# A change to a kernel

A Trainium2 kernel in Tile. Each change is traced through the code before it is run; then its result is given, and at the end why.

## The inputs

From the reference program:

~~~python
D_MODEL = 1024
BATCH = 1
SEQ = 512
DEPTH = 2
GRID_W = 64
CTX_LEN = 256
N_MIXERS = 2
N_ATTN_LAYERS = (DEPTH + 1) // 2
N_SSM_LAYERS = DEPTH // 2
EPS = 1e-6
HEAD_DIM = 64
N_HEADS = D_MODEL // HEAD_DIM
N_KV_HEADS = N_HEADS // 4
Q_PER_KV = N_HEADS // N_KV_HEADS
Q_DIM = N_HEADS * HEAD_DIM
QKV_DIM = (N_HEADS + 2 * N_KV_HEADS) * HEAD_DIM
WINDOW = 128
BLOCK = 128
ROPE_FREQS = HEAD_DIM // 4
ROPE_BASE = 10000.0
D_INNER = 2 * D_MODEL
SSM_HEAD_DIM = 64
SSM_HEADS = D_INNER // SSM_HEAD_DIM
SSM_GROUPS = 8
HEADS_PER_GROUP = SSM_HEADS // SSM_GROUPS
D_STATE = 128
D_CONV = 3
CHUNK = 128
CONV_DIM = D_INNER + 2 * SSM_GROUPS * D_STATE
IN_PROJ_DIM = D_INNER + CONV_DIM + 2 * SSM_HEADS
D_FF = ((8 * D_MODEL // 3 + 255) // 256) * 256
kernel_name = "hybrid_swa_ssd_diffusion_trunk"
F32 = jnp.float32
_drawn_inputs = setup_inputs
def setup_inputs(seed: int = 0) -> dict:
    key = jax.random.key(seed)
    ks = jax.random.split(key, 24)
    nrm = lambda k, shape, s: jax.random.normal(k, shape, F32) * s
    dt_init = jnp.exp(jax.random.uniform(ks[16], (N_SSM_LAYERS, 2, SSM_HEADS), F32,
                                         minval=math.log(1e-3), maxval=math.log(1e-1)))
    return {
        "x": nrm(ks[0], (BATCH, SEQ, D_MODEL), 1.0),
        "c": nrm(ks[1], (BATCH, D_MODEL), 1.0),
        "ctx": nrm(ks[2], (BATCH, CTX_LEN, D_MODEL), 1.0),
        "c_ctx": nrm(ks[3], (D_MODEL,), 1.0),
        "ada_w": nrm(ks[4], (DEPTH, D_MODEL, 6 * D_MODEL), 0.5 * D_MODEL ** -0.5),
        "ada_b": nrm(ks[5], (DEPTH, 6 * D_MODEL), 0.01),
        "norm_mix_g": 1.0 + nrm(ks[6], (DEPTH, D_MODEL), 0.05),
        "norm_ffn_g": 1.0 + nrm(ks[7], (DEPTH, D_MODEL), 0.05),
        "attn_w_qkv": nrm(ks[8], (N_ATTN_LAYERS, D_MODEL, QKV_DIM), D_MODEL ** -0.5),
        "attn_w_o": nrm(ks[9], (N_ATTN_LAYERS, Q_DIM, D_MODEL), Q_DIM ** -0.5),
        "attn_sinks": nrm(ks[10], (N_ATTN_LAYERS, N_HEADS), 1.0),
        "ssm_w_in": nrm(ks[11], (N_SSM_LAYERS, D_MODEL, IN_PROJ_DIM), D_MODEL ** -0.5),
        "ssm_conv_w": nrm(ks[12], (N_SSM_LAYERS, D_CONV, CONV_DIM), D_CONV ** -0.5),
        "ssm_conv_b": nrm(ks[13], (N_SSM_LAYERS, CONV_DIM), 0.01),
        "ssm_dt_bias": dt_init + jnp.log(-jnp.expm1(-dt_init)),
        "ssm_A_log": jnp.log(jax.random.uniform(ks[14], (N_SSM_LAYERS, 2, SSM_HEADS), F32, minval=1.0, maxval=16.0)),
        "ssm_D": 1.0 + nrm(ks[15], (N_SSM_LAYERS, SSM_HEADS), 0.1),
        "ssm_norm_g": 1.0 + nrm(ks[17], (N_SSM_LAYERS, D_INNER), 0.05),
        "ssm_w_out": nrm(ks[18], (N_SSM_LAYERS, D_INNER, D_MODEL), D_INNER ** -0.5),
        "ffn_w_gate": nrm(ks[19], (DEPTH, D_MODEL, D_FF), D_MODEL ** -0.5),
        "ffn_w_up": nrm(ks[20], (DEPTH, D_MODEL, D_FF), D_MODEL ** -0.5),
        "ffn_w_down": nrm(ks[21], (DEPTH, D_FF, D_MODEL), D_FF ** -0.5),
        "final_norm_g": 1.0 + nrm(ks[22], (D_MODEL,), 0.05),
    }
def setup_inputs(seed=0):
    import zlib
    import numpy as np
    out = dict(_drawn_inputs(seed))
    spreads = {}
    factors = {'ada_b': 3.406,
     'norm_mix_g': 2.797,
     'attn_sinks': 64.0,
     'ssm_conv_b': 8.0,
     'ssm_D': 44.944,
     'ssm_norm_g': 3.928}
    for name, (base, spread) in spreads.items():
        noise = np.random.default_rng([zlib.crc32(name.encode()), seed]).standard_normal(out[name].shape)
        drawn = base * np.exp(spread * noise) if base else spread * noise
        out[name] = __import__('jax').numpy.asarray(drawn.astype(out[name].dtype))
    for name, factor in factors.items():
        out[name] = (out[name] * factor).astype(out[name].dtype)
    return out
~~~

## The kernel

This version passes the check below. Parts that the changes do not touch are left out, as marked.

~~~python
from contextlib import ExitStack
import numpy as np
import concourse.bass as bass
import concourse.tile as tile
from concourse import mybir
from concourse._compat import with_exitstack
F32 = mybir.dt.float32
F32R = mybir.dt.float32r
AF = mybir.ActivationFunctionType
ALU = mybir.AluOpType
AX = mybir.AxisListType
PSUM = bass.MemoryType.PSUM
P = 128
D = 1024
KT = D // P
L = 512
NL = L // P
C = 256
NC_ = C // P
NT = NL + NC_
# ... lines 21 to 26 left out
def shape_consts():
    p = np.arange(P)[:, None]
    f = np.arange(P)[None, :]
    ident = (p == f).astype(np.float32)
# ... lines 31 to 47 left out
        self.nc, self.raw, self.pools = nc, raw, []
# ... lines 49 to 54 left out
        t = self.raw.tile([P, 1024], F32, tag="raw", name=f"raw{self.n}")
# ... lines 56 to 105 left out
def kernel_body(ctx: ExitStack, tc: tile.TileContext, x, c, ctx_in, c_ctx, ada_w, ada_b,
# ... lines 107 to 111 left out
    cp = ctx.enter_context(tc.tile_pool(name="cp", bufs=1))
    raw = ctx.enter_context(tc.tile_pool(name="raw", bufs=4))
    w1 = ctx.enter_context(tc.tile_pool(name="w1", bufs=4, reuse_waits="tile"))
    small = ctx.enter_context(tc.tile_pool(name="small", bufs=4))
    dram = ctx.enter_context(tc.tile_pool(name="dram", bufs=1, space=bass.MemoryType.DRAM))
# ... lines 117 to 119 left out
    w2 = es_w.enter_context(tc.tile_pool(name="w2", bufs=4, reuse_waits="tile"))
# ... lines 121 to 126 left out
    ident = cp.tile([P, P], F32, name="ident")
# ... lines 128 to 134 left out
    a_neg = cp.tile([P, 64], F32, name="a_neg")
# ... lines 136 to 140 left out
    pt = es_k.enter_context(tc.tile_pool(name="ptK", bufs=1, space=PSUM, reuse_waits="tile"))
    pk = es_k.enter_context(tc.tile_pool(name="pkA", bufs=6, space=PSUM, reuse_waits="tile"))
    with tc.tile_pool(name="init", bufs=1) as ip:
# ... lines 144 to 161 left out
        tp = pk.tile([P, 512], F32, tag="kv", name="tpA")
# ... lines 163 to 178 left out
    def ada_steps(layer, ja, jb, ch, pp, slots=None):
        nm = f"{layer}_{ja}_{ch}"
        slots = slots or [(raw, "raw")]
# ... lines 182 to 200 left out
        tp = ps
# ... lines 202 to 205 left out
        for i, j in enumerate((ja, jb)):
# ... lines 207 to 214 left out
            if j in (2, 5) and ch == 3:
# ... lines 216 to 218 left out
                rows = sb[0:16, i * P:(i + 1) * P]
# ... lines 220 to 271 left out
    hp = es_o.enter_context(tc.tile_pool(name="hA", bufs=NT, reuse_waits="tile"))
# ... lines 273 to 280 left out
        def tile(self, shape, dt, tag=None, name=None, bufs=None):
            return self.pool.tile(shape, dt, tag=self.tag, name=name, **self.kw)
# ... lines 283 to 307 left out
        for ta, tb_ in pairs:
# ... lines 309 to 353 left out
    def rope(ps, t, nh, name):
# ... lines 355 to 361 left out
        for s in range(2):
            nc.vector.tensor_tensor(out=v4(t2[:, :n])[:, :, :, s, :], in0=v4(ps[:, :n])[:, :, :, 1 - s, :],
                                    in1=sv[:, :, s, :].unsqueeze(1).broadcast_to([P, nh, 2, 16]), op=ALU.mult)
        nc.gpsimd.tensor_tensor(out=t1[:, :n], in0=t1[:, :n], in1=t2[:, :n], op=ALU.add)
# ... lines 366 to 368 left out
    kth = atp.tile([P, 4, L + C], F32R, name="kth")
    ktl = atp.tile([P, 4, L + C], F32R, name="ktl")
    vt = [None] * NT
    kk_of = {}
    def kv_evac(t):
        ps = kvp[t]
        vt[t] = atp.tile([P, 4, 64], F32, name=f"v_{t}")
        nc.scalar.copy(out=vt[t], in_=ps[:, 256:512].rearrange("p (g d) -> p g d", g=4))
        kf = rope(ps, t, 4, f"k{t}") if t < NL else ps[:, 0:256]
        kf = kf.rearrange("p (g d) -> p g d", g=4).unsqueeze(2).broadcast_to([P, 4, 2, 64])
        kk = kk_of[t] = late.tile([P, 2, 4, 2, 64], F32R, tag="pr", name=f"kk_{t}", bufs=6)
        nc.scalar.copy(out=kk[:, 0], in_=kf)
        nc.vector.tensor_tensor(out=kk[:, 1], in0=kf, in1=kk[:, 0].bitcast(F32), op=ALU.subtract)
    def k_turn(t, pools):
        k0 = (t - NL) * P if t >= NL else C + t * P
        for i, dst in enumerate((kth, ktl)):
            tp = pools[i].tile([P, 512], F32R, tag="t", name=f"ktp_{t}_{i}")
            for g in range(4):
                nc.tensor.transpose(tp[:, g * P:(g + 1) * P], kk_of[t][:, i, g], identr)
            nc.scalar.copy(out=dst[:, :, k0:k0 + P], in_=tp.rearrange("p (g k) -> p g k", g=4).bitcast(F32))
    qT, qhl, qps = {}, {}, {}
    def q_gemm(w, k, pool):
        t, b = work[w]
        if k == 0:
            qps[w] = pool.tile([P, 512], F32, tag="g", name=f"q_{t}_{b}")
# ... lines 394 to 396 left out
    def q_evac(w):
# ... lines 398 to 402 left out
        nc.scalar.copy(out=q[:, :, 0, :], in_=qf)
        nc.vector.tensor_tensor(out=q[:, :, 1, :], in0=qf, in1=q[:, :, 0, :].bitcast(F32), op=ALU.subtract)
    def q_turn(w, i):
# ... lines 406 to 408 left out
        tp = pt.tile([P, 512], F32R, tag="t", name=f"qtp_{t}_{b}_{i}")
        for r in range(4):
            nc.tensor.transpose(tp[:, r * P:(r + 1) * P], qhl[w][:, 4 * i + r], identr)
        nc.scalar.copy(out=qT[t, b][:, 4 * i:4 * i + 4, :], in_=tp.rearrange("p (g k) -> p g k", g=4).bitcast(F32))
# ... lines 413 to 431 left out
    pt = es_a.enter_context(tc.tile_pool(name="ptA", bufs=3, space=PSUM, reuse_waits="tile"))
# ... lines 433 to 435 left out
    oh, ol = [None] * NT, [None] * NT
# ... lines 437 to 439 left out
    def scores(t, b, h0, nh):
# ... lines 441 to 449 left out
        if t >= NL:
            S = psS.tile([P, 1024], F32, tag="S", name=f"S_{nm}")
            for r in range(nh):
                for i, kk in enumerate((kth, ktl)):
                    nc.tensor.matmul(S[:, r * C:(r + 1) * C], lhsT=q[:, h0 + r, :], rhs=kk[:, g, 0:C], start=i == 0, stop=i == 1)
            sv = S.rearrange("p (r n) -> p r n", r=nh)
            nc.vector.tensor_reduce(out=mx, in_=sv, axis=AX.X, op=ALU.max)
            nc.scalar.copy(out=pr[:, :, :n], in_=sv)
            yield
        for r in range(nh if t < NL else 0):
            S = psS.tile([P, 1024], F32, tag="S", name=f"S_{nm}_{r}")
            pv = pr[:, r, :n]
            for i, kk in enumerate((kth, ktl)):
                nc.tensor.matmul(S[:, 256:512], lhsT=q[:, h0 + r, :], rhs=kk[:, g, 0:C], start=i == 0, stop=i == 1)
                nc.tensor.matmul(S[:, 512:512 + n - C], lhsT=q[:, h0 + r, :],
                                 rhs=kk[:, g, C + k_lo * P:C + (k_hi + 1) * P], start=i == 0, stop=i == 1)
# ... lines 466 to 470 left out
            nc.vector.tensor_tensor_reduce(out=pv, in0=sv, in1=mk, scale=1.0, scalar=-3e38,
                                           op0=ALU.add, op1=ALU.max, accum_out=mx[:, r:r + 1])
            if r == 0:
                yield
# ... lines 475 to 477 left out
        yield
    def weights(t, b, h0, nh):
# ... lines 480 to 484 left out
        for r in range(nh):
            pv = pr[:, r, :n + 1]
            nc.scalar.activation(out=pv, in_=pv, func=AF.Exp, bias=neg[:, r:r + 1], scale=0.125, accum_out=den[:, r:r + 1])
        nc.vector.reciprocal(out=rin, in_=den)
# ... lines 489 to 492 left out
    def evac(dst, src):
        nc.scalar.copy(out=dst, in_=src)
    def values(t, b, h0, nh):
# ... lines 496 to 501 left out
        def turn(k0):
            kts = keys[k0:k0 + 4 // nh]
            m = w * len(kts)
            tp = pt.tile([P, 512], F32, tag="t", name=f"ptp_{nm}_{k0}")
            for a in range(len(kts)):
                for r in range(nh):
                    nc.tensor.transpose(tp[:, a * w + r * P:a * w + (r + 1) * P], pr[:, r, (k0 + a) * P:(k0 + a + 1) * P], ident)
            ph = late.tile([P, 512], F32, tag="ph", name=f"ph_{nm}_{k0}", bufs=3)
            evac(ph[:, :m], tp[:, :m])
            turned.append(ph)
        def use(k0):
# ... lines 513 to 519 left out
            for a, kt in enumerate(keys[k0:k0 + 4 // nh]):
# ... lines 521 to 524 left out
            if k0 + 4 // nh >= len(keys) and (h0 + nh) % 4 == 0:
                pov = po.pop((t, g))[:, 0:2 * P].rearrange("p (a q) -> p a q", a=2)
                nc.scalar.copy(out=oh[t][:, 2 * g:2 * g + 2, :], in_=pov)
# ... lines 528 to 532 left out
    for w, (t, b) in enumerate(work):
# ... lines 534 to 553 left out
    def filler(i, share):
        need = max([(p_ + 1) / (f_[0] - i) if f_[0] > i else 99 for p_, f_ in enumerate(fill)] or [0])
        owed[0] += need * share
        while owed[0] >= 0.5:
            k_ = next((k for k, f_ in enumerate(fill) if f_[1] <= i), None)
# ... lines 559 to 584 left out
    for i, u in enumerate(seq):
# ... lines 586 to 616 left out
    pools["nrm"] = es_n.enter_context(tc.tile_pool(name="nrm0", bufs=2, side="right", reuse_waits="tile"))
    es_b = ExitStack()
    tb = es_b.enter_context(tc.tile_pool(name="tB", bufs=2, reuse_waits="tile"))
    pm = ctx.enter_context(tc.tile_pool(name="pm", bufs=2, space=PSUM, reuse_waits="tile"))
    psum = {k: PP(pm, k) for k in "abcd"}
    x_mid = dram.tile([NT, P, D], F32, name="x_mid")
    def h_tiles(name, ctx_too=True):
        hr, hc = pools["hr"], pools["hc"]
        r = [hr.tile([P, KT, L], F32R, tag="lat_hi", name=f"{name}_lh"), hr.tile([P, KT, L], F32R, tag="lat_lo", name=f"{name}_ll")]
        if ctx_too:
            r += [hc.tile([P, KT, C], F32R, tag="ctx_hi", name=f"{name}_ch"), hc.tile([P, KT, C], F32R, tag="ctx_lo", name=f"{name}_cl")]
# ... lines 628 to 640 left out
    def add_gated(xt, ps, gate, hf, tmp, name):
# ... lines 642 to 644 left out
        nc.gpsimd.tensor_tensor(out=xt[:, sl], in0=xt[:, sl], in1=g, op=ALU.add)
    class Blocks:
# ... lines 647 to 655 left out
        def put(self, j, ks, src):
            hi, lo = [x_[:, ks] for x_ in self.f[j]]
            nc.scalar.copy(out=hi, in_=src)
            nc.vector.tensor_tensor(out=lo, in0=src, in1=hi.bitcast(F32), op=ALU.subtract)
        def factors(self, more, tmp):
# ... lines 661 to 663 left out
            for i in range(2):
                ks = slice(2 * i, 2 * i + 2)
                b11, b12, b21, b22 = tmp[i], *tmp[2:]
                for e, (t_, b) in enumerate(((b11, q[0, 0]), (b12, q[0, 1]), (b22, q[1, 1]), (b21, q[1, 0]))):
                    eng = nc.gpsimd if e < 2 else nc.vector
                    eng.tensor_tensor(out=t_, in0=b[0][:, ks].bitcast(F32), in1=b[1][:, ks].bitcast(F32), op=ALU.add)
# ... lines 670 to 684 left out
    for t, hf in [(t, hf) for t in (4, 0, 1, 5) for hf in range(2)] + [(t, hf) for hf in range(2) for t in (2, 3)]:
# ... lines 686 to 689 left out
        ps = psum["ab"[hf]].tile([P, 512], F32, name=f"wo_{t}_{hf}")
# ... lines 691 to 704 left out
    w2 = es_w.enter_context(tc.tile_pool(name="w2f", bufs=2, reuse_waits="tile"))
    W.pools = [w1, w1, w2]
    W.at = 2
    slots = [(raw, "raw"), (raw, "raw"), (w1, "whi"), (w2, "wlo")]
    def ffn(layer, h, extra, acc, xt, gate, es, sections, order, between, up_done, finish, mid):
# ... lines 710 to 712 left out
        bufs = 2 + max(sections)
# ... lines 714 to 718 left out
        def parts(a, m):
            r = pair(F32R, m)
            for (ah, al), (_, u_) in zip(r, a):
                nc.scalar.copy(out=ah, in_=u_)
                (nc.vector if (layer, m) in ((0, 18), (1, 20)) else nc.gpsimd).tensor_tensor(out=al, in0=u_, in1=ah.bitcast(F32), op=ALU.subtract)
            return r
        def up_first():
            a = pair(F32, "f0")
            us = [[[x_.rearrange("p (k n) -> p k n", k=KT) for x_ in W.split(src(w, m))] for w in (ffn_gate, ffn_up)] for m in range(2)]
            for e in range(8):
                y_, x_, i = e // 4, e // 2 % 2, e % 2
                ps = psum["ad"[e % 2]].tile([P, 512], F32, name=f"p_{layer}_{y_}_{x_}_{i}")[:, 0:nh]
                wh, wl = us[x_][i]
# ... lines 732 to 738 left out
                g_, u_ = [t_[:, q[y_]] for t_ in a[x_]]
# ... lines 740 to 746 left out
        def up_strassen(m):
# ... lines 748 to 750 left out
            for e, (i, j) in enumerate(seq):
                (c11, c12), (c21, c22) = [[a[x_][i][:, s_] for s_ in q] for x_ in range(2)]
                ps = psum["ac"[e % 2]].tile([P, 512], F32, name=f"p_{layer}_{m}_{i}_{j}")[:, 0:nh]
# ... lines 754 to 758 left out
                if j == 1:
                    nc.scalar.copy(out=c12, in_=ps)
                for to, other in {1: (), 2: ((c11, c12),), 6: ((c12, c12),), 7: ((c21, c12),), 5: ((c12, c12), (c22, c21)), 3: ((c12, c12),),
                                  4: ((c21, c21),)}[j]:
                    nc.vector.tensor_tensor(out=to, in0=ps, in1=other, op=ALU.add)
            for x_, (g_, u_) in enumerate(a):
                nc.scalar.activation(out=g_, in_=g_, func=AF.Silu)
                (nc.vector if x_ else nc.gpsimd).tensor_tensor(out=u_, in0=u_, in1=g_, op=ALU.mult)
            return parts(a, m)
        m0 = 0
        for si, size in enumerate(sections):
# ... lines 770 to 777 left out
            wd = [W.split(ffn_down[layer][m * P:(m + 1) * P, :].unsqueeze(1)) for m in ms]
# ... lines 779 to 782 left out
            def down(t, hf, i0, i1):
                if i0 == 0:
                    pd[t, hf] = psum["bd"[hf]].tile([P, 512], F32, name=f"pd_{layer}_{si}_{t}_{hf}")
# ... lines 786 to 792 left out
            for t, hf in groups:
# ... lines 794 to 798 left out
                elif si == 0:
                    nc.scalar.copy(out=acc[t][:, sl], in_=ps)
                else:
                    nc.vector.tensor_tensor(out=acc[t][:, sl], in0=ps, in1=acc[t][:, sl], op=ALU.add)
# ... lines 803 to 806 left out
    for t in range(NT):
# ... lines 808 to 811 left out
    def ada_between(m):
        if m == 4:
            G2.extend(load_gate(0, 5, 2))
        if m == 18:
            for e, t in enumerate((4, 5, 0, 1, 2, 3)):
                r = raw.tile([P, D], F32, tag="raw", name=f"xr_{t}")
                nc.sync.dma_start(out=r, in_=x_mid[t])
                nc.gpsimd.tensor_tensor(out=xt[t], in0=xt[t], in1=G2[0 if t < NL else 1], op=ALU.mult)
                nc.vector.tensor_tensor(out=xt[t], in0=xt[t], in1=r, op=ALU.add)
        if m in [1,3,5,7,9,11,13,15,17,19] and chunks:
            ada_chunk(*chunks.pop(0), psum["d"], slots)
# ... lines 823 to 834 left out
    def up_done():
        es_t.close()
        es_q.close()
        pools["hr"] = ctx.enter_context(tc.tile_pool(name="hR", bufs=1, side="right", reuse_waits="tile"))
        pools["gt"] = ctx.enter_context(tc.tile_pool(name="gt", bufs=2, side="right", reuse_waits="tile"))
        pools["hc"] = es_h.enter_context(tc.tile_pool(name="hC", bufs=1, side="right", reuse_waits="tile"))
        pools["nrm"] = es_n1.enter_context(tc.tile_pool(name="nrm", bufs=2, side="right", reuse_waits="tile"))
        es_m[0] = on_pe()
    es_h, es_n1 = ExitStack(), ExitStack()
    hD = []
    def first_norm(t, hf, ps, tf):
# ... lines 846 to 848 left out
        if not hD:
            hD.extend(h_tiles("hD"))
        turn_oldest(keep=1)
        for k_ in LA[t]:
            if k_ == "n":
                steps.append(ada_steps(*chunks.pop(0), psum["d"], slots))
# ... lines 855 to 857 left out
        norm_later(xt[t], 0 if t < NL else 1, 1, 0, h_slice(hD, t), f"l1_{t}")
# ... lines 859 to 870 left out
    ENGINES = [mybir.EngineType.PE, mybir.EngineType.DVE, mybir.EngineType.Activation, mybir.EngineType.Pool, mybir.EngineType.SP]
    sc = es_s.enter_context(tc.tile_pool(name="sc", bufs=1, reuse_waits="tile"))
    y_mid = dram.tile([NL, P, DIN], F32, name="y_mid")
    scst = sc.tile([P, 5 * P], F32, name="scst")
    nc.scalar.dma_start(out=scst, in_=ssm_c)
    tri = [scst[:, i * P:(i + 1) * P] for i in range(5)]
    dskip = sc.tile([P, 32], F32, name="dskip")
    nc.scalar.dma_start(out=dskip, in_=ssm_D[0].partition_broadcast(P))
    dtb = sc.tile([64, 1], F32, name="dtb")
    nc.scalar.dma_start(out=dtb, in_=dt_bias[0].rearrange("d h -> (d h)").unsqueeze(1))
    dt = sc.tile([P, NT, 64], F32, name="dt")
    cum = sc.tile([P, NL, 64], F32, name="cum")
    ecum = sc.tile([P, NL, 64], F32, name="ecum")
    dtw = sc.tile([P, NT, 64], F32, name="dtw")
    dec = sc.tile([P, NL, 64], F32, name="dec")
    cum_rows = dram.tile([2, 32, L], F32, name="cum_rows")
    sp = es_s.enter_context(tc.tile_pool(name="sp", bufs=2, reuse_waits="tile"))
    def dt_steps():
        r_ = W.load(w_in[0][:, 6144:6208].rearrange("(k p) n -> p k n", p=P))[:, 0:512]
        yield
        wh, wl = [sp.tile([P, 512], F32R, tag="w", name=f"dt_w{i}") for i in range(2)]
        nc.scalar.copy(out=wh, in_=r_)
        nc.vector.tensor_tensor(out=wl, in0=r_, in1=wh.bitcast(F32), op=ALU.subtract)
        ta = sp.tile([P, 2048], F32, tag="H", name="dt_a", bufs=1)
        tb_ = sp.tile([P, 1024], F32, tag="y", name="dt_b", bufs=1)
        m = NT * 64
# ... lines 897 to 932 stand in the diff
        for d in range(2):
# ... lines 934 to 952 stand in the diff
            cs_ = slice(32 * d, 32 * d + 32)
            nc.tensor.matmul(pev[:, 0:NL, cs_], lhsT=tri[2 + d], rhs=da[:, 0:NL, cs_], start=True, stop=True)
            for u in range(2):
                t = NL + u
                far = u == d
# ... lines 958 to 964 stand in the diff
            self.ap, self.k = ap, k
        def load(self):
            self.raw = W.load(self.ap)
        def hi(self):
            W.at += W.at % 2
            self.h, self.l = W.slot(), W.slot()
            nc.scalar.copy(out=self.h, in_=self.raw)
        def lo(self):
            nc.vector.tensor_tensor(out=self.l, in0=self.raw, in1=self.h.bitcast(F32), op=ALU.subtract)
            self.h, self.l = [x_.rearrange("p (k n) -> p k n", k=self.k) for x_ in (self.h, self.l)]
    banks = {"ac": "ab", "bd": "d"}
    turn_of = {"ac": 0, "bd": 0}
    def bank(kind, name):
        turn_of[kind] += 1
        tags = banks[kind]
        return psum[tags[turn_of[kind] % len(tags)]].tile([P, 512], F32, name=name)
    def group(g):
        r, st, steps = {}, {}, {}
        def new(name, shape, **kw):
            r[name] = sp.tile(shape, F32, tag=name, name=f"{name}_{g}", **kw)
        def step(name):
            def add(f):
                steps[name] = f
                return f
            return add
# ... lines 990 to 1002 left out
        def product(n, unit, ctx_part, f, dst, rows):
            w = C if ctx_part else L
            hs = hD[2:4] if ctx_part else hD[0:2]
            u_ = units[unit]
            def piece(i):
                if i == 0:
                    st["p" + n] = bank("ac", f"p{n}_{g}")
                for k in (range(4 * i, 4 * i + 4) if ctx_part else range(2 * i, 2 * i + 2)):
                    mm3(st["p" + n][:, :w], u_.h[:, k, :], u_.l[:, k, :], hs[0][:, k, :], hs[1][:, k, :], k == 0, k == KT - 1)
# ... lines 1012 to 1014 left out
            def _():
                st["f" + n] = dst()
                nc.scalar.activation(out=st["f" + n], in_=st["p" + n][:, :w], func=AF.Identity, bias=conv_bias[:, f:f + 1],
                                     scale=conv_taps[1][:, f:f + 1])
            @step(f"T1_{n}")
            def _():
                o = st["f" + n]
                nc.vector.scalar_tensor_tensor(out=o[:, 1:w], in0=st["p" + n][:, 0:w - 1], scalar=conv_taps[0][:, f:f + 1], in1=o[:, 1:w],
                                               op0=ALU.mult, op1=ALU.add)
            @step(f"T2_{n}")
            def _():
                o = st["f" + n]
                nc.vector.scalar_tensor_tensor(out=o[:, 0:w - 1], in0=st["p" + n][:, 1:w], scalar=conv_taps[2][:, f:f + 1], in1=o[:, 0:w - 1],
                                               op0=ALU.mult, op1=ALU.add)
# ... lines 1029 to 1031 left out
            if rows is None:
                return
            @step(f"t_{n}")
            def _():
                st["t" + n] = bank("bd", f"t{n}_{g}")
                for t in range(w // P):
                    nc.tensor.transpose(st["t" + n][:, t * P:(t + 1) * P], st["f" + n][:, t * P:(t + 1) * P], ident)
            @step(f"e_{n}")
            def _():
                nc.scalar.copy(out=rows(), in_=st["t" + n][:, 0:w].rearrange("p (t f) -> p t f", f=P))
        for i in range(2):
            cols = slice(i * P, (i + 1) * P)
            product(f"x{i}", f"x{i}", False, 2 * g + i, lambda i=i: sp.tile([P, L], F32, tag="xf", name=f"xf_{g}_{i}"),
                    lambda cols=cols: xt()[:, :, cols])
            product(f"k{i}", f"x{i}", True, 2 * g + i, lambda i=i: sp.tile([P, C], F32, tag="xcf", name=f"xcf_{g}_{i}", bufs=3),
                    lambda cols=cols: xc()[:, :, cols])
        product("b", "b", False, 16 + g, lambda: get("B", [P, L]), lambda: get("bt", [P, NL, P]))
        product("bc", "b", True, 16 + g, lambda: sp.tile([P, C], F32, tag="xcf", name=f"bcf_{g}", bufs=3), lambda: get("bc", [P, NC_, P]))
        product("c", "c", False, 24 + g, lambda: get("C", [P, L]), None)
        def z_piece(t, i):
            if i == 0:
                st["z", t] = bank("ac", f"pz_{g}_{t}")
            hh_, hl_ = h_slice(hD, t)
# ... lines 1055 to 1061 left out
        def bc64(ap):
            return ap.unsqueeze(2).broadcast_to([P, 4, 64])
# ... lines 1064 to 1066 left out
        def _():
            ps = st["cb"] = bank("bd", f"cb_ps_{g}")
            for t in range(NL):
                nc.tensor.matmul(ps[:, t * P:(t + 1) * P], lhsT=r["B"][:, t * P:(t + 1) * P], rhs=r["C"][:, t * P:(t + 1) * P],
                                 start=True, stop=True)
        def masked(d):
            r[f"cb{d}"] = sp.tile([P, NL, P], F32, tag=f"cb{d}", name=f"cb_{g}_{d}", bufs=1)
            nc.vector.tensor_tensor(out=r[f"cb{d}"], in0=st["cb"].rearrange("p (t i) -> p t i", t=NL),
                                    in1=tri[d].unsqueeze(1).broadcast_to([P, NL, P]), op=ALU.mult)
        def head(h):
            col = 4 * g + h
            hs = slice(h * 64, h * 64 + 64)
            @step(f"R_{h}")
            def _():
                st["R", h] = sp.tile([P, 2, NL, P], F32, tag="R", name=f"R_{g}_{h}", bufs=RB)
                nc.sync.dma_start(out=st["R", h].rearrange("p d t i -> p d (t i)"), in_=cum_rows[:, col, :].partition_broadcast(P))
            @step(f"SU_{h}")
            def _():
                e = st["R", h][:, 0]
                nc.vector.tensor_tensor(out=e, in0=e, in1=cum[:, :, col:col + 1].broadcast_to([P, NL, P]), op=ALU.subtract)
            @step(f"ST_{h}")
            def _():
                R = st["R", h]
                for t in range(NL):
                    nc.vector.scalar_tensor_tensor(out=R[:, 0, t, :], in0=R[:, 1, t, :], scalar=cum[:, t, 32 + col:33 + col], in1=R[:, 0, t, :],
                                                   op0=ALU.subtract, op1=ALU.min)
            @step(f"X_{h}")
            def _():
                e = st["R", h][:, 0]
                nc.scalar.activation(out=e, in_=e, func=AF.Exp)
            @step(f"WM_{h}")
            def _():
                st["w", h] = sp.tile([P, NL, P], F32, tag="w", name=f"w_{g}_{h}")
                nc.gpsimd.tensor_tensor(out=st["w", h], in0=r["cb0"], in1=dt[:, 0:NL, col:col + 1].broadcast_to([P, NL, P]), op=ALU.mult)
            @step(f"WS_{h}")
            def _():
                w = st["w", h]
                for t in range(NL):
                    nc.vector.scalar_tensor_tensor(out=w[:, t, :], in0=r["cb1"][:, t, :], scalar=dt[:, t, 32 + col:33 + col],
                                                   in1=w[:, t, :], op0=ALU.mult, op1=ALU.add)
# ... lines 1107 to 1110 left out
            def _():
                py = st["py", h] = bank("bd", f"py_{g}_{h}")[:, 0:256].rearrange("p (t f) -> p t f", t=NL)
                for t in range(NL):
                    nc.tensor.matmul(py[:, t, :], lhsT=st["w", h][:, t, :], rhs=r["xt"][:, t, hs], start=True, stop=True)
            @step(f"Y_{h}")
            def _():
                y = get("y", [P, NL, 4, 64], bufs=1)
                nc.vector.scalar_tensor_tensor(out=y[:, :, h, :], in0=r["xt"][:, :, hs], scalar=dskip[:, col:col + 1], in1=st["py", h],
                                               op0=ALU.mult, op1=ALU.add)
# ... lines 1120 to 1129 left out
        def ctx_state(d):
            H = get("H", [P, NL, 2, 256], bufs=1)
            nc.scalar.copy(out=H[:, (NL - 1) * d, d, :], in_=st["hc"][:, 256 * d:256 * d + 256])
# ... lines 1133 to 1143 left out
        def decayed(t, d):
            nc.gpsimd.tensor_tensor(out=heads_of(r["H"][:, t + 1 - 2 * d, d, :]), in0=heads_of(r["H"][:, t, d, :]),
                                    in1=bc64(dec[:, t, 32 * d + 4 * g:32 * d + 4 * g + 4]), op=ALU.mult)
        def advanced(t, d):
            dst = r["H"][:, t + 1 - 2 * d, d, :]
            nc.vector.tensor_tensor(out=dst, in0=st["s", t][:, 256 * d:256 * d + 256], in1=dst, op=ALU.add)
        def output(t):
            @step(f"po_{t}")
            def _():
                po = st["po", t] = bank("bd", f"po_{g}_{t}")
                nc.tensor.matmul(po, lhsT=r["C"][:, t * P:(t + 1) * P], rhs=r["H"][:, t].rearrange("p d f -> p (d f)"), start=True, stop=True)
            @step(f"YO_{t}")
            def _():
                yo = st["yo", t] = sp.tile([P, 2, 4, 64], F32, tag="yo", name=f"yo_{g}_{t}")
                ev = ecum[:, t, :].rearrange("p (d c) -> p d c", d=2)[:, :, 4 * g:4 * g + 4].unsqueeze(3).broadcast_to([P, 2, 4, 64])
                nc.vector.tensor_tensor(out=yo, in0=st["po", t].rearrange("p (d h f) -> p d h f", d=2, h=4), in1=ev, op=ALU.mult)
            @step(f"ya_{t}")
            def _():
                yo = st["yo", t]
                nc.gpsimd.tensor_tensor(out=yo[:, 0], in0=yo[:, 0], in1=yo[:, 1], op=ALU.add)
            @step(f"yb_{t}")
            def _():
                yt = r["y"][:, t]
                nc.gpsimd.tensor_tensor(out=yt, in0=yt, in1=st["yo", t][:, 0], op=ALU.add)
# ... lines 1168 to 1176 left out
            def _():
                ss = st["ss", t]
                nc.gpsimd.tensor_scalar(out=ss, in0=ss, scalar1=1.0 / 256, scalar2=EPS, op0=ALU.mult, op1=ALU.add)
# ... lines 1180 to 1194 left out
        steps |= {f"w_{t}": lambda t=t: weighted(r["xt"][:, t, :], t, (0, 1), ("v", t)) for t in (1, 2)} | {"w_03": weigh_outer}
        steps |= {f"st_{t}": lambda t=t: inner(t) for t in (1, 2)} | {"st_03": outer}
        for t, d in ((0, 0), (1, 0), (2, 0), (1, 1), (2, 1), (3, 1)):
            steps |= {f"p_{t}{d}": lambda t=t, d=d: decayed(t, d), f"a_{t}{d}": lambda t=t, d=d: advanced(t, d)}
        return steps
    PERIOD = 55.0
    PLACES = [{n: float(v) for n, v in zip(s_.split()[0::2], s_.split()[1::2])} for s_ in ("""
# ... lines 1202 to 1220 left out
    def do(name, g):
# ... lines 1222 to 1227 left out
    def y_transposed(half, t, dst, pool, banks):
        for q in range(2):
# ... lines 1230 to 1232 left out
            tp = psum[banks].tile([P, 512], F32, name=f"yT_{half}_{t}_{q}")
            for i in range(4):
                nc.tensor.transpose(tp[:, i * P:(i + 1) * P], yr[:, i * P:(i + 1) * P], ident)
            tv = tp.rearrange("p (k n) -> p k n", k=4)
            dh, dl = [x_[:, 4 * q:4 * q + 4, t * P:(t + 1) * P] for x_ in dst]
            nc.scalar.copy(out=dh, in_=tv)
# ... lines 1239 to 1242 left out
    def wout_gemm(half, hf, t, units, src, bank, tmp):
        ps = psum[bank].tile([P, 512], F32, name=f"so_{half}_{t}_{hf}")
# ... lines 1245 to 1256 left out
    class GainUnit(Unit):
# ... lines 1258 to 1260 left out
        def hi(self):
            W.at += W.at % 2
            self.h, self.l = [W.slot().rearrange("p (k n) -> p k n", k=2) for _ in range(2)]
            self.raw = self.raw.rearrange("p (k n) -> p k n", k=2)
            for i in range(2):
                nc.scalar.activation(out=self.h[:, i], in_=self.raw[:, i], func=AF.Copy, scale=self.gain[:, i:i + 1])
# ... lines 1267 to 1270 left out
    def y_load(t):
        if t % 2:
            yr[t] = [sp.tile([P, 512], F32, tag="xf", name=f"yr_{t}_{q}") for q in range(2)]
        else:
            v_ = sp.tile([P, NL, 256], F32, tag="xt" if t == 0 else "z", name=f"yr_{t}").rearrange("p n f -> p (n f)")
            yr[t] = [v_[:, 0:512], v_[:, 512:1024]]
        for q in range(2):
            nc.sync.dma_start(out=yr[t][q], in_=y_mid[t][:, q * 512:(q + 1) * 512])
    def y_turn(t):
        for q in range(2):
            tp = bank("ac", f"yT_0_{t}_{q}")
            for i in range(4):
                nc.tensor.transpose(tp[:, i * P:(i + 1) * P], yr[t][q][:, i * P:(i + 1) * P], ident)
            yr[t][q] = tp
    def y_parts(t):
        if not yA:
            yA.extend(h_tiles("yA", False))
        for q in range(2):
            tv = yr[t][q].rearrange("p (k n) -> p k n", k=4)
            dh, dl = [x_[:, 4 * q:4 * q + 4, t * P:(t + 1) * P] for x_ in yA]
            nc.scalar.copy(out=dh, in_=tv)
# ... lines 1292 to 1299 left out
    def output_projection():
        base = G * PERIOD
        at = sorted(base + v_ for n, v_ in PLACES[0].items() if n[:2] == "g_")
        r = [(base - 9, lambda: G1.extend(load_gate(1, 2, 1)))] + [(base - 8, lambda t=t: y_load(t)) for t in range(3)]
        r += [(at[0], xs_later)]
        todo = [("T", t) for t in range(NL)] + [(0, t, kk) for kk in range(4) for t in range(NL)] + [(1, t, kk) for kk in range(4) for t in range(2)]
        spread = zip(at, todo)
        for i, (x_, f_) in enumerate(spread):
            if f_[0] == "T":
                r += [(x_, lambda t=f_[1]: y_turn(t)), (x_ + 0.2, lambda t=f_[1]: y_parts(t))]
                if f_[1] == 1:
                    r += [(x_ + 0.1, lambda: y_load(3))]
                continue
            hf, t, kk = f_
            r += [(x_, lambda f_=f_: so_piece(*f_))]
            if kk == 3:
                r += [(x_ + 1.0, lambda t=t, hf=hf: add_gated(xt[t], so[hf, t], G1[0], hf, PP(sp, "xc"), f"so_0_{t}_{hf}"))]
            if hf == 0 and t == 3:
                u_ = un[1, kk] = GainUnit(1, kk)
                r += [(x_ - 4, u_.load), (x_ + 0.1, u_.hi), (x_ + 1.0, u_.lo)]
        for kk, n in enumerate(("x0", "x1", "b", "c")):
            u_ = un[0, kk] = GainUnit(0, kk)
            r += [(base + PLACES[0][f"{s_}_{n}"], f_) for s_, f_ in (("L", u_.load), ("H", u_.hi), ("D", u_.lo))]
        return r
    todo = []
    def at(x_, f, *a):
        todo.append((x_, lambda: f(*a)))
    def unit_at(n, load, hi, lo):
        for s_, x_ in zip("LHD", (load, hi, lo)):
            at(x_, do, f"{s_}_{n}", 0)
    def product_at(n, x_, conv=None, turn=None):
        m = 4 if n in ("x0", "x1", "b", "c") else 2
        for i in range(m):
            at(x_ + 1.4 * i, do, f"g_{n}_{i}", 0)
        x_ += 1.4 * m
        if n[0] == "z":
            at(x_ + 0.3, do, f"z_{n[1]}", 0)
            return
        conv = conv or x_ + 0.3
        turn = turn or conv + 4.3
        for s_, x_ in (("A", conv), ("T1", conv + 0.9), ("T2", conv + 1.7), ("S", conv + 2.7), ("t", turn), ("e", turn + 0.6)):
            at(x_, do, f"{s_}_{n}", 0)
    unit_at("x0", -12, -4, -3)
    unit_at("x1", -11.5, -2.5, -1.5)
    unit_at("z0", -11, -1, 0.2)
    unit_at("z1", -10.5, 1.5, 2.5)
    unit_at("b", -1, 33.1, 34.2)
    unit_at("c", 1, 38.9, 40.0)
    for n, x_ in (("z0", 6.4), ("z1", 9.2), ("z2", 16.0), ("z3", 24.6), ("x0", 27.4), ("x1", 33.0), ("b", 38.8), ("c", 44.4), ("bc", 50.0)):
        product_at(n, x_)
    product_at("k0", 0, 8.0, 15.6)
    product_at("k1", 2.8, 9.0, 15.7)
# ... lines 1352 to 1368 stand in the diff
    todo += [(place(i, n, g), lambda n=n, g=g: do(n, g)) for g in range(G) for i in range(2) for n in PLACES[i]
             if g or i and n[:2] != "R_"]
    todo += output_projection()
    with tc.manual_schedule(engines=set(ENGINES)):
        for x_, f_ in sorted(todo, key=lambda x_: x_[0]):
            if x_ > PERIOD:
                banks |= {"ac": "ac", "bd": "bd"}
            f_()
    lag.clear()
    assert not any(groups.values())
    un = [None, [u_ for (hf, _), u_ in un.items() if hf]]
    un[1] = [(u_.h.rearrange("p k n -> p (k n)"), u_.l.rearrange("p k n -> p (k n)")) for u_ in un[1]]
    es_s.close()
    es_w = ExitStack()
    w2 = es_w.enter_context(tc.tile_pool(name="w2b", bufs=4, reuse_waits="tile"))
    W.pools = [w1, w2]
    hx = es_w.enter_context(tc.tile_pool(name="hX", bufs=1, reuse_waits="tile"))
    es_y = ExitStack()
    yp = es_y.enter_context(tc.tile_pool(name="yT", bufs=1, reuse_waits="tile"))
    ty = es_y.enter_context(tc.tile_pool(name="tY", bufs=2, reuse_waits="tile"))
    yB = [yp.tile([P, KT, L], F32R, name=f"yB_{n}") for n in range(2)]
    for t in range(NL):
        y_transposed(1, t, yB, PP(ty, "yr"), "d")
    for t in range(2, NL):
        wout_gemm(0, 1, t, un[1], yA, "a", ty)
    units = [wout_units(1, hf) for hf in range(2)]
    hv = [x_.rearrange("p k n -> p (k n)").rearrange("p (j k n) -> j p k n", j=4, k=4) for x_ in h_tiles("hF", False)]
    hF = Blocks([[0, 1], [2, 3]], [[x_[j] for x_ in hv] for j in range(4)])
# ... lines 1397 to 1408 left out
    def finish(t, hf, ps, tf):
# ... lines 1410 to 1414 left out
        nc.vector.tensor_tensor(out=xt[t][:, sl], in0=xt[t][:, sl], in1=o[:, sl], op=ALU.add)
        nc.scalar.activation(out=o[:, sl], in_=xt[t][:, sl], func=AF.Square, accum_out=ss[:, hf:hf + 1])
        nc.gpsimd.tensor_scalar(out=ss[:, hf:hf + 1], in0=ss[:, hf:hf + 1], scalar1=1.0 / D, scalar2=ss[:, 0:1] if hf else EPS,
                                op0=ALU.mult, op1=ALU.add)
# ... lines 1419 to 1434 left out
    def more1():
# ... lines 1436 to 1439 left out
        return [[hx.tile([P, 4, L // 2], F32R, name=f"hF_{i}{e}") for e in "hl"] for i in range(4, 7)], tmp
    def settle(m):
        if m == 18:
            for t in range(NL):
                nc.gpsimd.tensor_tensor(out=ys[t], in0=ys[t], in1=G2[0], op=ALU.mult)
                nc.vector.tensor_tensor(out=xt[t], in0=xt[t], in1=ys[t], op=ALU.add)
# ... lines 1446 to 1453 left out
def kernel(**inputs):
    import concourse.bacc as bacc
    from concourse.bass_utils import run_bass_kernel_spmd
# ... lines 1457 to 1463 left out
    args.append(nc.dram_tensor("out_0_dram", (1, L, D), F32, kind="ExternalOutput").ap())
# ... lines 1465 to 1468 left out
~~~

## The check

Each version is built for the chip and then run in the instruction-level simulator with its race detector on. The run must end, and the outputs must be finite and agree with the reference within bounds. A version can fail by a data race, a semaphore race, a deadlock, NaN or inf, wrong values, a read of memory that it has not written, or a refusal by the build. The simulator fills memory that was never written with NaN and refuses most reads of bytes that still belong to an earlier tile. Tile gives a tile its slot at its first write; tiles of one tag take their slots in the order in which the code first writes them, while other ready work may be reordered; a deadlock over slots is found when the kernel is built. The race detector takes semaphore waits and drains, with what follows from them, as order. Queue order serves between TensorE's matmuls and transposes, except in the row-tile case below; on another engine it does not order a compute instruction's write after an earlier compute instruction's read, whatever the distance. It also counts as data races, when nothing orders them, two engines on one PSUM bank and 32-partition quadrant, reads included; two matmuls from different row tiles of one tiling mode into one bank and quadrant; and two Pool instructions in which different Q7 cores both read or both write the same 16 partitions, the cores being counted from each operand's start partition. A wait on an engine's compute instruction covers its earlier compute instructions. Most reads of SBUF or PSUM bytes last written under another tensor's name are refused, padding included.

## Change 1, to the kernel above

~~~diff
--- before.py
+++ after.py
@@ -897,36 +897,39 @@
         raw_dt = ta[0:64, 0:L + C]
         xv, e, w = [ta[:, L + C + i * m:L + C + i * m + m] for i in range(3)]
         w2, q = tb_[:, 0:m], tb_[:, m:2 * m]
-        for n, hs, off in ((C, hD[2:4], L), (L, hD[0:2], 0)):
-            yield
+        dtf = dt.rearrange("p t c -> p (t c)")
+        da = e.rearrange("p (t c) -> p t c", t=NT)
+        def sizes(ts, hs):
+            n, off = len(ts) * P, ts[0] * P
             ps = psum["a"].tile([P, 512], F32, name=f"dt_{n}")
             for k in range(KT):
                 mm3(ps[0:64, :n], wh[:, k * 64:(k + 1) * 64], wl[:, k * 64:(k + 1) * 64], hs[0][:, k, :], hs[1][:, k, :], k == 0, k == KT - 1)
             nc.vector.tensor_scalar(out=raw_dt[:, off:off + n], in0=ps[0:64, :n], scalar1=dtb, scalar2=None, op0=ALU.add)
-        yield
-        tp = psum["d"].tile([P, 512], F32, name="dtT")
-        for t in range(NT):
-            nc.tensor.transpose(tp[:, t * 64:(t + 1) * 64], raw_dt[:, t * P:(t + 1) * P], ident[0:64, 0:64])
-        nc.vector.tensor_copy(out=xv, in_=tp[:, :m])
-        nc.vector.scalar_tensor_tensor(out=e, in0=xv, scalar=-1.0, in1=xv, op0=ALU.mult, op1=ALU.max)
-        nc.scalar.activation(out=e, in_=e, func=AF.Exp, scale=-1.0)
-        nc.vector.tensor_scalar(out=xv, in0=xv, scalar1=0.0, scalar2=None, op0=ALU.max)
-        yield
-        nc.vector.tensor_scalar(out=w, in0=e, scalar1=2.0, scalar2=None, op0=ALU.add)
-        nc.vector.reciprocal(out=w, in_=w)
-        yield
-        nc.vector.tensor_tensor(out=w, in0=w, in1=e, op=ALU.mult)
-        nc.vector.tensor_tensor(out=w2, in0=w, in1=w, op=ALU.mult)
-        nc.vector.tensor_scalar(out=q, in0=w2, scalar1=1.0 / 17.0, scalar2=None, op0=ALU.mult)
-        for d in (15, 13, 11, 9, 7, 5, 3):
-            if d == 9:
-                yield
-            nc.vector.scalar_tensor_tensor(out=q, in0=q, scalar=1.0 / d, in1=w2, op0=ALU.add, op1=ALU.mult)
-        nc.vector.scalar_tensor_tensor(out=q, in0=q, scalar=1.0, in1=w, op0=ALU.add, op1=ALU.mult)
-        dtf = dt.rearrange("p t c -> p (t c)")
-        nc.vector.scalar_tensor_tensor(out=dtf, in0=q, scalar=2.0, in1=xv, op0=ALU.mult, op1=ALU.add)
-        da = e.rearrange("p (t c) -> p t c", t=NT)
-        nc.vector.tensor_tensor(out=da, in0=dt, in1=a_neg.unsqueeze(1).broadcast_to([P, NT, 64]), op=ALU.mult)
+            yield
+            tp = psum["d"].tile([P, 512], F32, name=f"dtT_{n}")
+            for i, t in enumerate(ts):
+                nc.tensor.transpose(tp[:, i * 64:(i + 1) * 64], raw_dt[:, t * P:(t + 1) * P], ident[0:64, 0:64])
+            x_, e_, w_, v_, q_, d_ = [a_[:, 64 * ts[0]:64 * ts[-1] + 64] for a_ in (xv, e, w, w2, q, dtf)]
+            nc.vector.tensor_copy(out=x_, in_=tp[:, :n // 2])
+            nc.vector.scalar_tensor_tensor(out=e_, in0=x_, scalar=-1.0, in1=x_, op0=ALU.mult, op1=ALU.max)
+            nc.scalar.activation(out=e_, in_=e_, func=AF.Exp, scale=-1.0)
+            nc.vector.tensor_scalar(out=x_, in0=x_, scalar1=0.0, scalar2=None, op0=ALU.max)
+            yield
+            nc.vector.tensor_scalar(out=w_, in0=e_, scalar1=2.0, scalar2=None, op0=ALU.add)
+            nc.vector.reciprocal(out=w_, in_=w_)
+            nc.vector.tensor_tensor(out=w_, in0=w_, in1=e_, op=ALU.mult)
+            nc.vector.tensor_tensor(out=v_, in0=w_, in1=w_, op=ALU.mult)
+            nc.vector.tensor_scalar(out=q_, in0=v_, scalar1=1.0 / 17.0, scalar2=None, op0=ALU.mult)
+            yield
+            for d in (15, 13, 11, 9, 7, 5, 3):
+                nc.vector.scalar_tensor_tensor(out=q_, in0=q_, scalar=1.0 / d, in1=v_, op0=ALU.add, op1=ALU.mult)
+            nc.vector.scalar_tensor_tensor(out=q_, in0=q_, scalar=1.0, in1=w_, op0=ALU.add, op1=ALU.mult)
+            nc.vector.scalar_tensor_tensor(out=d_, in0=q_, scalar=2.0, in1=x_, op0=ALU.mult, op1=ALU.add)
+            nc.vector.tensor_tensor(out=da[:, ts[0]:ts[-1] + 1, :], in0=dt[:, ts[0]:ts[-1] + 1, :],
+                                    in1=a_neg.unsqueeze(1).broadcast_to([P, len(ts), 64]), op=ALU.mult)
+        for ts, hs in ((range(NL, NT), hD[2:4]), (range(NL), hD[0:2])):
+            yield
+            yield from sizes(ts, hs)
         yield
         pc = psum["c"].tile([P, 512], F32, name="cum_ps")
         pcv = pc[:, 0:256].rearrange("p (t c) -> p t c", t=NL)
@@ -934,19 +937,8 @@
             cs_ = slice(32 * d, 32 * d + 32)
             nc.tensor.matmul(pcv[:, :, cs_], lhsT=tri[d], rhs=da[:, 0:NL, cs_], start=True, stop=True)
         nc.scalar.copy(out=cum, in_=pcv)
-        ptot = psum["c"].tile([P, 512], F32, name="tot_ps")
-        ptv = ptot[:, 0:256].rearrange("p (t c) -> p t c", t=NL)
+        ptv = pc[:, 256:512].rearrange("p (t c) -> p t c", t=NL)
         nc.tensor.matmul(ptv, lhsT=tri[4], rhs=da[:, 0:NL, :], start=True, stop=True)
-        yield
-        ct = psum["d"].tile([P, 512], F32, name="cumT")
-        for t in range(NL):
-            nc.tensor.transpose(ct[0:64, t * P:(t + 1) * P], cum[:, t, :], ident)
-        rows = ta[0:64, 0:L]
-        nc.scalar.copy(out=rows, in_=ct[0:64, :])
-        nc.sync.dma_start(out=cum_rows.rearrange("d h n -> (d h) n"), in_=rows)
-        nc.scalar.activation(out=ecum, in_=pcv, func=AF.Exp)
-        nc.scalar.activation(out=dec, in_=ptv, func=AF.Exp)
-        yield
         pe = psum["c"].tile([P, 512], F32, name="end_ps")
         pev = pe[:, 0:384].rearrange("p (t c) -> p t c", t=NT)
         for d in range(2):
@@ -958,7 +950,17 @@
                 nc.tensor.matmul(pev[:, t, cs_], lhsT=tri[2 + d], rhs=da[:, t, cs_], start=True, stop=not far)
                 if far:
                     nc.tensor.matmul(pev[:, t, cs_], lhsT=tri[4], rhs=da[:, NL + 1 - u, cs_], start=False, stop=True)
+        yield
+        ct = psum["d"].tile([P, 512], F32, name="cumT")
+        for t in range(NL):
+            nc.tensor.transpose(ct[0:64, t * P:(t + 1) * P], cum[:, t, :], ident)
+        rows = ta[0:64, 0:L]
+        nc.scalar.copy(out=rows, in_=ct[0:64, :])
+        nc.sync.dma_start(out=cum_rows.rearrange("d h n -> (d h) n"), in_=rows)
         nc.scalar.activation(out=dtw, in_=pev, func=AF.Exp)
+        nc.scalar.activation(out=ecum, in_=pcv, func=AF.Exp)
+        nc.scalar.activation(out=dec, in_=ptv, func=AF.Exp)
+        yield
         nc.vector.tensor_tensor(out=dtw, in0=dtw, in1=dt, op=ALU.mult)
     class Unit:
         def __init__(self, ap, k):
@@ -1352,17 +1354,17 @@
     for i, x_ in enumerate((4.0, 5.65, 12.0, 12.4)):
         at(x_, lambda i=i: next(lag[i // 2], None))
     dts = dt_steps()
-    for x_ in (-0.8, 3.5, 12.8, 19.0, 26.2, 29.4, 33.4, 37.6, 44.5, 46.5, 49.5):
+    for x_ in (-0.8, 3.5, 12.8, 15.8, 18.0, 18.1, 19.0, 25.9, 28.0, 29.5, 38.7, 40.1, 41.5):
         at(x_, lambda: next(dts, None))
     for h in (2, 3, 1, 0):
-        at(48.0, do, f"R_{h}", 0)
+        at(42.0, do, f"R_{h}", 0)
     def delay(n, g):
-        return (12.0, 7.0, 3.0, 0.0)[min(max(g - (n[:2] == "R_"), 0), 3)]
+        return (8.0, 5.0, 2.0, 0.0)[min(max(g - (n[:2] == "R_"), 0), 3)]
     def place(i, n, g):
         if g == G - 1 and n[:2] == "z_":
             return g * PERIOD + PLACES[0][f"g_z{n[2]}_1"] + 2
         if g == 0 and n[:2] in ("SU", "ST"):
-            return max(PLACES[i][n] + delay(n, 0), 58 + 0.01 * PLACES[i][n])
+            return max(PLACES[i][n] + delay(n, 0), 52 + 0.01 * PLACES[i][n])
         if g == 1 and n == "L_b":
             return 35.0
         return g * PERIOD + PLACES[i][n] + (delay(n, g) if i else 0)
~~~

### Trace

1. The diff, hunk by hunk.
 - Hunk 1, first part: one chain over all six tiles becomes `sizes(ts, hs)`, run for tiles 4 and 5, then for tiles 0 to 3. It uses psum "a" (`dt_256`, `dt_512`), psum "d" (`dtT_256`, `dtT_512`), and column slices of `ta`, `tb_` and `dt`.
 - Hunk 1, tail, and hunk 2: the totals move from their own "c" tile into columns 256:512 of `pc`. `end_ps` is built earlier, before `cumT`.
 - Hunk 3: the exponentials `dtw`, `ecum` and `dec` follow the `cum_rows` store, and the `dtw` product gets a segment of its own.
 - Hunk 4: there are 13 times for `next(dts)`. `R_h` of group 0 moves from 48 to 42, the delays become 8, 5, 2, 0, and the SU/ST floor falls from 58 to 52.

2. Slices. `ta` has 2048 columns: `raw_dt` takes 0:768, and `xv`, `e`, `w` take 384 each, ending at 1920. For `ts = range(4, 6)`, n = 256 and off = 512, so the write is `raw_dt[:, 512:768]`. The work slices are 256:384, and `tp[:, :n // 2]` is 128 columns, equal to 2 x 64. For `range(0, 4)`, n = 512, off = 0, the slices are 0:256 and the tp read is 256 columns. Shapes agree. The two passes together fill all 384 columns of `dt` and `da` before `cum_ps`. The transposes read tiles 4 and 5, which that pass has just written, so there is no unwritten read.

3. Do the yields match the times? There is one yield after the load, then four per pass (one before `sizes`, three inside), one before `pc`, one before `ct` and one before the last product. That is 1 + 8 + 1 + 1 + 1 = 12 yields, so 13 segments against 13 times.
 - -0.8: load.
 - 3.5: split of the weight.
 - 12.8: context product.
 - 15.8: context transposes and Exp.
 - 18.0 and 18.1: context series.
 - 19.0: latent product.
 - 25.9: latent transposes and Exp.
 - 28.0 and 29.5: latent series.
 - 38.7: cumulative sums.
 - 40.1: rows and exponentials.
 - 41.5: `dtw` product.
 
 The count closes.

4. Is "c" short of slots? `pm` has `bufs=2` per tag. Formerly `cum_ps`, `tot_ps` and `end_ps` were three tiles. Now `cum_ps` and `end_ps` are two, and both fit at once. The totals matmul with `start=True` clears the has_written bits of the bank, not the data, as the Trainium skill's PSUM page says. The `pcv` products are finished by then, and nothing accumulates onto them. The ScalarE read by `nc.scalar.copy(out=cum, in_=pcv)` and the later TensorE write of `ptv` are on one tensor and one bank, which Tile serializes. `end_ps` groups: for d = 0, u = 0 the pair is not far; for u = 1 no; `far = u == d` gives u = 0 at d = 0, with its second matmul directly after its first. This order is as before. This place closes.

5. Tag "a" in the new order. The `bank("ac")` turns give k0 to b, k1 to a, z0 to b, z1 to a. k1 is last read by `T2_k1` at 9.0 + 1.7 = 10.7, and z1 by `z_1` at 9.2 + 2.8 + 0.3 = 12.3. `dt_256` at 12.8 and `dt_512` at 19.0 are each read in their own segment. No wait there points forward.

6. Tag "d" needs the same count. Before 55, `banks = {"ac": "ab", "bd": "d"}`, so every `bank("bd")` is tag "d" with two slots. With four tags at two banks each, all eight PSUM banks are taken, so a third "d" bank does not exist. Who is in "d" near 15.8?
 - `product_at("k0", 0, 8.0, 15.6)` puts `t_k0` at 15.6 and `e_k0` at `turn + 0.6` = 16.2.
 - `product_at("k1", 2.8, 9.0, 15.7)` puts `t_k1` at 15.7 and `e_k1` at 16.3.
 - `next(dts)` at 15.8 runs `tp = psum["d"].tile(..., name=f"dtT_{n}")` and its transposes.
 
 The order of first writes is therefore `tk0_0`, `tk1_0`, `dtT_256`. The first two hold both slots. Each is released only after its `nc.scalar.copy(out=rows(), in_=st["t" + n]...)`, at 16.2 and 16.3.

7. Is that only a delay? `dtT_256` waits for `e_k0`, a ScalarE copy. That copy is ready once `t_k0` is done, so it matters what precedes it on ScalarE. The 15.8 segment also issues `nc.scalar.activation(out=e_, in_=e_, func=AF.Exp, scale=-1.0)`, before 16.2. The Exp reads `e_`, written by `scalar_tensor_tensor` from `x_`, which `nc.vector.tensor_copy(out=x_, in_=tp[:, :n // 2])` fills from `dtT_256`. The chain is:
 - ScalarE `e_k0` stands behind the Exp.
 - The Exp waits for the VectorE pair.
 - The VectorE pair waits for the transposes into `dtT_256`.
 - The transposes wait for a "d" slot, which is released by `e_k0`.
 
 That is a cycle.

8. Can the order be relaxed? The calls run under `with tc.manual_schedule(engines=set(ENGINES))`, with PE, DVE, Activation, Pool and SP all in the set, over a list sorted by time. By its name and use, this keeps the written order on each engine, so `e_k0` is not pulled ahead of the Exp. The Trainium skill describes the ScalarE queue as strict FIFO, so the chip would not pass it either. The body of `do` is left out. Its calls for k0 and k1 at 15.6, 15.7, 16.2 and 16.3 name these steps directly.

9. Did the old placement avoid this? The old `dtT` came in the fifth segment, at 26.2. `e_k0` and `e_k1` at 16.2 and 16.3 were long past, and `t_x0` falls at 27.4 + 5.6 + 0.3 + 4.3 = 37.6. No third "d" tile was live, so the cycle is new. The latent `dtT_512` at 25.9 is free of it for the same reason, and `cumT` at 40.1 comes after `e_x0` at 38.2.

10. Remaining places. `R_h` at 42.0 follows the `cum_rows` store at 40.1. SU/ST at 52 or later follow `cum` at 38.7. `dtw` at 41.5 is earlier than its old 49.5, while its consumers move by only 4. The `C` product of group 0 is finished by `S_c` at 44.4 + 5.6 + 0.3 + 2.7 = 53.0. Whether the group 0 steps at `PLACES[1] + 8` stay behind it rests on the left-out table, so no finding is taken from that.

11. Weighing. The slot cycle over "d" follows from printed numbers: three first writes at 15.6, 15.7 and 15.8 against two slots, with the releasing copy behind a dependent Exp on the same engine. It is met when the build schedules the kernel, before any value exists. The other changes close, or rest on the unseen table. The forecast is a deadlock found by the build.

Verdict before the run: it deadlocks (chance of passing: 6 in 100).

### Result

The version deadlocked.

~~~text
DeadlockException: Deadlock detected!
Tile raw95_9584 (needed by I-9585, InstDMACopy from kernel.py::58) is waiting for a slot of tag 'raw' of pool 'raw' (bufs=4); all of that tag's slots are held by raw90_9151, raw92_9169, raw93_9384, raw94_9536.
Tile dtT_256_9361 (needed by I-9362, InstMatmult from kernel.py::911) is waiting for a slot of tag 'd' of pool 'pm' (bufs=2); all of that tag's slots are held by tk0_0_9355, tk1_0_9358.
If the tiles on a line above must be live at the same time, raise bufs= for their tag or give some of them another tag.
  line 1467, in kernel: with tile.TileContext(nc, schedule_with_timeline_sim=True) as tc:
~~~

## Trying a fix

Steps 6 to 8 found this: dtT_256, wanted at 15.8, waits on tk0_0 and tk1_0, whose copies at 16.2 and 16.3 stand behind its own Exp. The raw95 line is likely only ScalarE's stall reaching the weight loads. The segment must come after both copies.

~~~diff
--- before.py
+++ after.py
@@ -1355,5 +1355,5 @@
         at(x_, lambda i=i: next(lag[i // 2], None))
     dts = dt_steps()
-    for x_ in (-0.8, 3.5, 12.8, 15.8, 18.0, 18.1, 19.0, 25.9, 28.0, 29.5, 38.7, 40.1, 41.5):
+    for x_ in (-0.8, 3.5, 12.8, 16.4, 18.0, 18.1, 19.0, 25.9, 28.0, 29.5, 38.7, 40.1, 41.5):
         at(x_, lambda: next(dts, None))
     for h in (2, 3, 1, 0):
~~~

At 16.4 both copies precede the Exp on ScalarE, so the two d slots free without it. There are still 13 times in ascending order, the series still follows at 18.0, and dtT_512 at 25.9 and cumT at 40.1 meet no pair of unread d tiles. What may still be hidden is group 0 at its shorter delays, or the four R loads at 42.0, which depend on the left-out places and RB. The tracing itself reached the scheduler without an error, which favours a pass. Chance of passing: 85 in 100.

The patched version passed the check.

The run confirms that the cycle over "d" is gone and shows no further fault under this check; the patched version was not run on a chip. Moving one time cures the fault, giving up only 0.6 of the earlier place. "The segment must come after both copies" is too strong: `dtT_256` needs one slot, so it is enough that the segment comes after `e_k0` at 16.2. The reading of the raw95 line guessed at left-out lines. No other printed place needs mending.

## Why change 1 failed

Under `manual_schedule` a slot is asked for where the step stands in the sorted list, so a tile must not wait for a read that stands on its engine behind work needing that tile. The slot count and the holders come from the message, the ScalarE link from the code. Before the change the transposes stood at 26.2, after both copies.

On a chip. The build stops while the instructions are being ordered, so no program exists and nothing reaches a chip.

The trace in hindsight. The forecast was right, by the true cause; steps 6 and 7 decided it. Step 4 is false at "For d = 0, u = 0 the pair is not far": `far = u == d` is true there, as the same step says two clauses later. Step 8 took in-order issue from the name `manual_schedule` and left the body of `do` unseen; the message bears out the slot order, and the pass after one time was moved fits the issue order. The patched version keeps the other 12 times, the shared `pc` bank, the 41.5 product and the shorter delays, so what steps 3 and 4 closed, and what step 10 left open, led to no failure in that check.

To carry over. When a step moves to a new time in a manually ordered list, list the live tiles of each tag from which it takes a tile, in PSUM or SBUF. If they fill the slots, check that the last use that frees the needed slot, and whatever that use waits for, comes earlier on its engine than any instruction that depends on the new tile.
